# A change to a kernel

A Trainium2 kernel in raw Bass. Each change is traced through the code before it is run; then its result is given, and at the end why.

## The inputs

From the reference program:

~~~python
D_MODEL = 1024
BATCH = 1
SEQ = 256
DEPTH = 2
HEAD_DIM = 64
DIL_PAIRS = ((128, 1), (512, 4), (2048, 16))
N_DIL_GROUPS = len(DIL_PAIRS)
DIL_HEADS_PER_GROUP = 4
DIL_HEADS = N_DIL_GROUPS * DIL_HEADS_PER_GROUP
SB_HEADS = 4
DIL_WIDTH = DIL_HEADS * HEAD_DIM
SB_WIDTH = SB_HEADS * HEAD_DIM
DIL_OUT_WIDTH = DIL_HEADS_PER_GROUP * HEAD_DIM
N_BRANCHES = 2
IN_COLS = 3 * DIL_WIDTH + 3 * SB_WIDTH + N_BRANCHES * D_MODEL
D_FF = 2816
CONV_WIDTH = 3
ROPE_THETA = 500000.0
ROPE_DIM = HEAD_DIM // 4
Q_BLOCK = 128
NORM_EPS = 1e-5
MAX_POS_OFFSET = 4096
MASK_VALUE = -1e30
DEPTH_2 = 1
D_MIX = D_MODEL
GDN_WIDTH = D_MIX // 2
GDN_HEAD_DIM = 128
GDN_HEADS = GDN_WIDTH // GDN_HEAD_DIM
GDN_CHUNK = 64
LRU_WIDTH = D_MIX - GDN_WIDTH
LRU_BLOCKS = 8
LRU_BLOCK_DIM = LRU_WIDTH // LRU_BLOCKS
LRU_C = 8.0
CONV_WIDTH_2 = 4
D_FF_2 = 4 * D_MODEL
EPS = 1e-6
SPLIT_SIZES = (3 * GDN_WIDTH, GDN_WIDTH, GDN_HEADS, GDN_HEADS, LRU_WIDTH, LRU_WIDTH)
IN_COLS_2 = sum(SPLIT_SIZES)
def setup_inputs(seed=0):
    out = dict(first_inputs(seed))
    for name, value in second_inputs(seed + 1).items():
        if name != "x":
            out[name + "_2"] = value
    return out
def setup_inputs(seed=0):
    import zlib
    import numpy as np
    out = dict(_drawn_inputs(seed))
    spreads = {}
    factors = {'conv_b': 3.338,
     'norm_mix_w_2': 3.584,
     'gdn_norm_w_2': 18.183,
     'lru_conv_b_2': 10.263,
     'lru_gate_a_b_2': 200.0,
     'lru_gate_x_b_2': 64.0,
     'norm_mlp_w_2': 11.406,
     'final_norm_w_2': 21.888}
    for name, (base, spread) in spreads.items():
        noise = np.random.default_rng([zlib.crc32(name.encode()), seed]).standard_normal(out[name].shape)
        drawn = base * np.exp(spread * noise) if base else spread * noise
        out[name] = __import__('jax').numpy.asarray(drawn.astype(out[name].dtype))
    for name, factor in factors.items():
        out[name] = (out[name] * factor).astype(out[name].dtype)
    return out
~~~

## The kernel

This version passes the check below. Parts that the changes do not touch are left out, as marked.

~~~python
from contextlib import ExitStack
import numpy as np
import concourse.bass as bass
from concourse import mybir
F32 = mybir.dt.float32
F32R = mybir.dt.float32r
I32 = mybir.dt.int32
ACT = mybir.ActivationFunctionType
ALU = mybir.AluOpType
P = 128
T = 256
NB = T // P
D = 1024
KD = D // P
DEPTH = 2
# ... lines 16 to 25 left out
FF_TILES = FF // P
# ... lines 27 to 30 left out
GH = 4
# ... lines 32 to 64 left out
BANK_SC, BANK_T, BANK_O = 3, 5, 7
Y_ORDER = ((0, 0), (0, 1), (1, 0), (1, 1))
Y_BANKS = (BANK_SC, BANK_SC + 1, BANK_T + 1, BANK_O)
# ... lines 68 to 145 left out
def lru_blocks(a):
    out = np.zeros((P, 2, LT, P), np.float32)
    for n, name in enumerate(("lru_gate_a_w_2", "lru_gate_x_w_2")):
# ... lines 149 to 152 left out
class Slab:
    def __init__(self, n, stage, src, chunks, cols, index):
        self.n, self.stage, self.src, self.chunks, self.cols, self.index = n, stage, src, chunks, cols, index
        self.tiles = []
        self.freed = None
class Plan:
    def __init__(self, w):
# ... lines 160 to 165 left out
        for l in range(DEPTH):
# ... lines 167 to 179 left out
            for half, (f0, n) in enumerate(PARTS1):
# ... lines 181 to 195 left out
        for half, r in (("lru", GH * P), ("gdn", 0)):
            for c in range(4):
                self.add((2, "out", half), w["w_out_2"][0][r:r + LT * P, 256 * c:256 * c + 256], "xs")
        for half, (f0, n) in enumerate(PARTS2):
# ... lines 200 to 205 left out
            for p in range(n // 2):
                r = (f0 + 2 * p) * P
                self.add((2, "down", half), w["w_ff2_2"][0][r:r + 2 * P, :], None)
                self.slabs[-1].freed = ("y_piece", p + 1)
# ... lines 210 to 223 left out
        index = len(self.stages.setdefault(stage, []))
# ... lines 225 to 247 left out
    def place(self):
        self.banks, self.at = [], []
        room = 0
        for t, kind in enumerate(self.kinds):
# ... lines 252 to 268 left out
    def due(self, name, value):
        fresh = value > self.covered.get(name, 0)
        if fresh:
            self.covered[name] = value
        return fresh
# ... lines 274 to 279 left out
SEMS = [
# ... lines 281 to 283 left out
    "x_turned", "x_tile", "square", "sq_added", "xg_full", "xg_hi", "xg_lo", "stat_sum", "var", "rs_guess", "rstd", "rtok_sum", "rtok",
# ... lines 285 to 287 left out
    "hid_hi", "hid_lo",
    "gate_raw", "gate", "ya_gated", "yb_gated", "mixed",
    "a_tile", "a_tap", "a_conv", "a_silu", "a_scaled", "h_tile", "r_tile", "r_square",
    "c_tile", "c_tap", "c_conv", "c_silu", "b_rows", "b_turned", "ba_tile", "lg_tile", "z_tile", "z_silu",
    "d_cum", "d_rows", "d_sum", "d_spread", "d_turned", "d_kk", "d_x0", "d_ax", "d_x", "d_xt", "d_new", "d_state", "d_pred",
    "d_out", "e_beta", "e_rate", "e_shift", "e_log", "e_decay", "e_cum", "e_last", "e_edec", "e_ecum", "e_erow",
# ... lines 294 to 300 stand in the diff
    plan = Plan(w)
    with ExitStack() as ctx:
        S = {n: ctx.enter_context(nc.semaphore(n)) for n in SEMS}
        def sb(name, cols, dt=F32):
            return ctx.enter_context(nc.sbuf_tensor("sb_" + name, [P, cols], dt))[:, :]
        raw = sb("raw", SLOTS * SLAB)
        w_hi = sb("w_hi", SLOTS * SLAB, F32R)
        w_lo = sb("w_lo", SLOTS * SLAB, F32R)
        xt = sb("xt", KD * T)
        xg_hi = sb("xg_hi", KD * T, F32R)
# ... lines 311 to 321 left out
        psum = ctx.enter_context(nc.psum_tensor("psum", [P, 8, 512], F32))
        def C(name, a=0, b=None):
            at, n = CONST_COLS[name]
            return cst[:, at + a:at + (n if b is None else b)]
# ... lines 326 to 336 left out
        def tl(buf, i, n=T):
            return buf[:, i * n:(i + 1) * n]
# ... lines 339 to 371 left out
        gain_rows, y_out = scratch[:, 0:D], scratch[:, D:3 * D]
# ... lines 373 to 376 left out
        def part(buf, s):
            i = s.n % SLOTS
            return buf[:, i * SLAB:i * SLAB + s.chunks * s.cols]
# ... lines 380 to 394 left out
        def xg_parts(i):
            return tl(xg_hi, i), tl(xg_lo, i)
        def hid_parts(first=0):
            return lambda i: (hid_hi(first + i), hid_lo(first + i))
        def by_chunk(buf, s):
            return part(buf, s).rearrange("p (k c) -> p k c", k=s.chunks)
# ... lines 401 to 416 left out
        Y_VAR, Y_GUESS, Y_TMP, Y_RS = (sm(4 + NB * i, NB) for i in range(4))
# ... lines 418 to 454 left out
        def _(eng):
            q = Count()
            eng.dma_start(cst[:, 0:EARLY], consts_d[:, 0:EARLY]).then_inc(S["load_consts"], 16)
            for s in plan.slabs:
                if s.n >= SLOTS:
                    name, value = plan.slabs[s.n - SLOTS].low
                    if q.due(name, value):
                        eng.wait_ge(S[name], value)
                eng.dma_start(by_chunk(raw, s), s.src.rearrange("(k p) c -> p k c", p=P))\
                    .then_inc(S[f"slab_in{s.n % SLOTS}"], 16)
                if s.n == 0:
                    eng.dma_start(par, params_d).then_inc(S["load_params"], 16)
                    for n in range(4):
                        cols = slice(n * 2 * P, (n + 1) * 2 * P)
                        eng.dma_start(x_in.rearrange("p (b d) -> p b d", b=NB)[:, :, cols],
                                      w["x"][0].rearrange("(b p) d -> p b d", p=P)[:, :, cols]).then_inc(S[f"load_x{n}"], 16)
                if s.n == 2:
                    eng.dma_start(COS.bitcast(I32), w["positions"].to_broadcast([P, T])).then_inc(S["load_pos"], 16)
                    eng.dma_start(cst[:, EARLY:], consts_d[:, EARLY:]).then_inc(S["load_rest"], 16)
                if s.stage == (2, "in") and s.index == 3:
                    if q.due("q_tile", 12 * DEPTH):
                        eng.wait_ge(S["q_tile"], 12 * DEPTH)
                    eng.dma_start(l_w, lru_d).then_inc(S["load_lru"], 16)
                if s.stage == (2, "up", 0) and s.index == 3:
                    if q.due("x_tile", KD + 24 * DEPTH + 2 * KD):
                        eng.wait_ge(S["x_tile"], KD + 24 * DEPTH + 2 * KD)
                    if q.due("hid_lo", LO_BEFORE_MLP):
                        eng.wait_ge(S["hid_lo"], LO_BEFORE_MLP)
# ... lines 483 to 490 stand in the diff
        @block.tensor
        def _(pe):
            q = Count()
            def mul(ps, lhsT, rhs, start=True, stop=True):
                return nc.tensor.matmul(ps, lhsT, rhs, start=start, stop=stop, skip_group_check=True)
            def sides(s, t, j):
                c = slice(j * P, j * P + P)
                ps = main_bank(t)[0:s.cols, :] if s.kind == "ba" else main_bank(t)
                return ps, c, lambda a: by_parity(a)[:, j, :] if s.kind == "vd" else a[:, c]
            def main_tile(s, t, j, act, base, k0=0, first=True, last=True, middle=None, chunks=None):
# ... lines 501 to 512 stand in the diff
                if first and chunks[0] == 0 and half == 0 and bank >= RING:
                    for before in plan.banks[bank - RING]:
                        for name, value in plan.readers[before]:
                            if q.due(name, value):
                                pe.wait_ge(S[name], value)
# ... lines 518 to 521 left out
                for k in chunks:
                    if q.due(act[1], base + k0 + k + 1):
                        pe.wait_ge(S[act[1]], base + k0 + k + 1)
                    if middle and k == 3 * s.chunks // 4:
                        middle()
                    starts = first and k == 0
# ... lines 528 to 538 left out
            def low_tile(s, t, j, act, k0=0, last=True, chunks=None):
                chunks = chunks or range(s.chunks)
                name, value = s.low
                if q.due(name, value):
                    pe.wait_ge(S[name], value)
                lo = by_chunk(w_lo, s)
                ps, c, mine = sides(s, t, j)
                for k in chunks:
                    ends = last and k == s.chunks - 1
                    if plan.kinds[t] in plan.WIDE:
                        mm = mul(ps, lo[:, k, c], hid_hi(act[2] + k0 + k), False, ends)
                        continue
                    ah, al = act[0](k0 + k)
                    if s.kind in ("v", "vd"):
                        mm = mul(ps, mine(ah), lo[:, k, :], False, ends)
                    else:
                        mm = mul(ps, lo[:, k, :] if s.kind == "ba" else lo[:, k, c], ah, False, ends)
                if last and chunks[-1] == s.chunks - 1:
                    mm.then_inc(S["main_tile"], 1)
                return mm
            def slab_two(s, act, base, between, amid=lambda i: None):
                for j, t in enumerate(s.tiles):
                    main_tile(s, t, j, act, base, middle=lambda: amid(2 * s.index + j))
                    between(2 * s.index + j)
            def down(stage, base, n):
                for s in plan.stages[stage]:
                    last = s.index % 2 == 1
                    tiles = s.tiles if last else plan.slabs[s.n + 1].tiles
                    for j, t in enumerate(tiles):
# ... lines 568 to 570 left out
            def stat(two=False):
                kinds = 2 if two else 1
                pe.wait_ge(S["sq_added"], q.next("sq_added", (KD - 1) * kinds))
                for n in range(kinds):
                    mul(psum[:, BANK_T + n, 0:T], C("ones"), SUMS[n]).then_inc(S["stat_sum"], 1)
# ... lines 576 to 616 left out
            for l in range(DEPTH):
# ... lines 618 to 653 left out
                def dil_a(pu):
# ... lines 655 to 660 left out
                    for g, (at, keys) in enumerate(((0, T), (T, P), (T + P, P))):
# ... lines 662 to 681 left out
                def dil_c(pu):
# ... lines 683 to 690 left out
                    for i, (g, kb) in enumerate(dil_blocks(qb)):
# ... lines 692 to 697 left out
                for s in plan.stages[(l, "in")]:
# ... lines 699 to 713 left out
                    def between(i):
                        if i == (0 if l else 2):
                            stat()
                        if i == (3 if l else 5):
                            token_factor(2 * l + 1, True)
                    if s.raw:
                        for j in range(2):
                            between(2 * s.index + j)
                    elif s.index == (0 if l else 1):
                        opening(s, xg, xg_base, between)
                    else:
                        slab_two(s, xg, xg_base, between)
# ... lines 726 to 739 left out
                for half, (f0, n) in enumerate(PARTS1):
                    for s in plan.stages[(l, "up", half)]:
                        if half or s.index:
                            slab_two(s, xg, xg_base, lambda i: None)
                        else:
                            opening(s, xg, xg_base, lambda i: None if i else stat())
# ... lines 746 to 773 left out
            def norm_sums(first, src, read):
                if q.due(*read):
                    pe.wait_ge(S[read[0]], read[1])
                for c in range(4):
                    if q.due("e_square", first + c + 1):
                        pe.wait_ge(S["e_square"], first + c + 1)
                    mul(psum[0:8, BANK_O, 0:T], C("pick", 7 - c, 15 - c), tl(src, c), c == 0, c == 3)\
                        .then_inc(S["d_sum"], 1)
            def spread(bank, rows):
                for n, c in enumerate(rows):
# ... lines 784 to 794 left out
            def turn_blocks(bank, src):
                for h in range(GH):
                    for half, rows in enumerate(HALVES):
# ... lines 798 to 803 left out
            def level_ax(lv):
                for b in range(NB):
                    if q.due("e_x", 2 * (lv - 1) + b + 1):
                        pe.wait_ge(S["e_x"], 2 * (lv - 1) + b + 1)
                    for h in range(GH):
# ... lines 809 to 812 left out
                        for half, rows in enumerate(HALVES):
# ... lines 814 to 816 left out
            def level_x(lv):
                for b in range(NB):
# ... lines 819 to 822 left out
                    for h in range(GH):
# ... lines 824 to 827 left out
                        for half, rows in enumerate(HALVES):
# ... lines 829 to 904 left out
                mm.then_inc(S["d_out"], 1)
            def spread_out():
                if q.due("e_rs", 1):
                    pe.wait_ge(S["e_rs"], 1)
                spread(BANK_SC, (0, 1))
# ... lines 910 to 915 stand in the diff
                        if i == 18:
                            turn_x(5)
                            level_ax(6)
                        else:
                            turn_x(i // 3 * 2 - 7)
                            level_ax(i // 3 * 2 - 6)
                    if i in (13, 16):
                        level_x(i // 3 * 2 - 6)
                    if i == 13:
                        norm_sums(0, sq, ("e_kdec", 1))
# ... lines 926 to 933 stand in the diff
                        decay_rows()
                    if i == 7:
                        products_k()
                    if i == 9:
                        first_x(0)
                    if i == 10:
                        level_ax(1)
                    if i in (11, 14, 17):
                        level_x(i // 3 * 2 - 5)
                    if i in (13, 16):
                        turn_x(i // 3 * 2 - 6)
                        level_ax(i // 3 * 2 - 5)
                    if i in (13, 14):
                        products_q(i - 13)
                    if 15 <= i < 19:
                        gate_logits(i - 15)
                    if i == 19:
                        turn_x(6)
                    if i in (19, 20):
                        turn_v(i - 19)
                    if i == 20:
                        new_first()
                    if i == 21:
                        state_behind()
                    if i == 22:
                        predicted()
                    if i == 23:
                        new_second()
                    if i == 24:
                        rule_out()
                    if i == 25:
                        norm_sums(4, o_square, ("e_vtok", 2))
                if s.kind == "ba":
                    for chunks in (range(0, KD - 3), range(KD - 3, KD)):
                        main_tile(s, s.tiles[0], 0, xg, xg_base, chunks=chunks)
                    between(0)
                else:
                    slab_two(s, xg, xg_base, between, amid)
            xg_base += KD
            def residual():
                if q.due("x_tile", X_TOTAL):
                    pe.wait_ge(S["x_tile"], X_TOTAL)
                for n, (b, half) in enumerate(Y_ORDER):
                    for i in range(4):
                        nc.tensor.matmul(psum[:, Y_BANKS[n], i * P:i * P + P], tl(xt, 4 * half + i)[:, b * P:b * P + P],
                                         C("ident"), start=i == 0, stop=False, is_transpose=True, skip_group_check=True)
            def by_token(s, b):
# ... lines 981 to 985 left out
                for half in range(2):
                    c = slice(512 * half, 512 * half + 512)
                    ps = psum[:, Y_BANKS[NB * b + half], :]
                    for k in range(2):
# ... lines 990 to 992 left out
                        ends = s is plan.stages[(2, "down", LAST)][-1] and k == 1
# ... lines 994 to 996 left out
                    if ends:
                        mm.then_inc(S["y_sum"], 1)
                return mm
            for s in plan.stages[(2, "out", "lru")]:
                if s.index == 0:
                    for chunks in (range(0, 2), range(2, LT)):
                        for j, t in enumerate(s.tiles):
                            main_tile(s, t, j, (hid_parts(GH), "hid_lo", GH), hid_base, chunks=chunks)
# ... lines 1005 to 1010 left out
            for half, (f0, n) in enumerate(PARTS2):
                def between(i):
                    if i == half == 0:
                        stat()
                    if i == 4 and half == LAST:
                        residual()
                for s in plan.stages[(2, "up", half)]:
                    if half or s.index:
                        slab_two(s, xg, xg_base, between)
                    else:
                        opening(s, xg, xg_base, between)
# ... lines 1022 to 1025 left out
            for s in pieces[:-2]:
                for b in range(NB):
                    mm = by_token(s, b)
                mm.then_inc(S["y_piece"], 1)
# ... lines 1030 to 1033 left out
        def _(act):
# ... lines 1035 to 1038 left out
            def f(out_, in_, func, **kw):
                return nc.scalar.activation(out_, in_, func, **kw)
            def split(n):
# ... lines 1042 to 1051 left out
                f(part(w_hi, s), part(raw, s), ACT.Copy).then_inc(S["split_hi"], 1)
# ... lines 1053 to 1057 left out
            def square_room(m, kinds=1, n=0):
# ... lines 1059 to 1064 left out
                    if n == kinds - 1:
                        q.next("sq_added", adds)
                        q.next("stat_sum", sums)
                if m >= 2:
                    if q.due("sq_added", q.taken["sq_added"] - adds + kinds * (max(m - 2, 1) - 1) + n + 1):
# ... lines 1070 to 1080 stand in the diff
                f(GUESS, VAR, ACT.Ln).then_inc(S["act_step"], q.one("act_step"))
                act.wait_ge(S["act_step"], q.sent["act_step"])
                f(GUESS, GUESS, ACT.Exp, scale=-0.5).then_inc(S["rs_guess"], 1)
            def hid_high(i, src):
                f(hid_hi(i), src, ACT.Copy).then_inc(S["hid_hi"], 1)
            def first_square(m):
                f(tl(sq, m % 4), tl(xt, m), ACT.Square).then_inc(S["square"], 1)
# ... lines 1088 to 1090 left out
            for m in range(KD):
                if q.due("x_tile", m + 1):
                    act.wait_ge(S["x_tile"], m + 1)
                f(tl(xg_full, m), tl(xt, m), ACT.Copy, scale=col("norm_mix0", m)).then_inc(S["xg_full"], q.one("xg_full"))
# ... lines 1095 to 1099 left out
                for i in range(2 * m - 10, 2 * m - 8 if m < KD - 1 else KD):
                    if i >= 0:
                        act.wait_ge(S["xg_full"], i + 1)
                        f(tl(xg_hi, i), tl(xg_full, i), ACT.Copy).then_inc(S["xg_hi"], 1)
# ... lines 1104 to 1110 left out
            for l in range(DEPTH):
                guess()
                slabs = plan.stages[(l, "in")]
                for s in slabs:
                    tick = s.index - TICK0
                    def sb_tick(h):
# ... lines 1117 to 1123 left out
                        f(log, log, ACT.Exp, scale=-1.0).then_inc(S["act_step"], q.one("act_step"))
# ... lines 1125 to 1130 left out
                    def dil_turned(u):
                        if q.due("dil_turned", 8 * l + u + 1):
                            act.wait_ge(S["dil_turned"], 8 * l + u + 1)
                        f(pT_of(u), psum[:, BANK_T + u % 2, :], ACT.Copy).then_inc(S["dil_pT"], 1)
                    def dil_exp(u):
                        if q.due("dil_masked", 8 * l + u + 1):
                            act.wait_ge(S["dil_masked"], 8 * l + u + 1)
                        f(prob_of(u), prob_of(u), ACT.Exp, scale=-1.0,
                                 bias=dil_bias[:, u:u + 1], accum_out=dil_den[:, u:u + 1]).then_inc(S["dil_exp"], 1)
                    def take(s):
                        if s.kind in ("v", "vd"):
                            first = 0 if s.kind == "v" else NB
                            for j, t in enumerate(s.tiles):
# ... lines 1144 to 1148 left out
                                f(tl(v_tok, j, 1024)[:, v0:v0 + T], main_bank(t), ACT.Copy,
                                  scale=rtok[:, first + j:first + j + 1]).then_inc(S["v_tile"], 1)
# ... lines 1151 to 1169 left out
                    if tick <= 0:
                        take(s)
                        split(s.n + SLOTS)
                        if l == 0 and s.index == 1:
# ... lines 1174 to 1176 left out
                            f(COS, SINR, ACT.Sin, scale=0.5).then_inc(S["sine"], 1)
# ... lines 1178 to 1184 left out
                for i in range(2):
                    f(by_parity(hid_hi(10 + i)), parted(tl(psum[:, BANK_O, :], i)), ACT.Copy).then_inc(S["hid_hi"], 1)
                sbr, sa = plan.stages[(l, "proj")]
                for n, (kind, m) in enumerate(PROJ_ORDER):
# ... lines 1189 to 1206 left out
                for half, (f0, n) in enumerate(PARTS1):
                    for s in plan.stages[(l, "up", half)]:
# ... lines 1209 to 1211 left out
                        for j in range(2):
                            i = f0 + s.index // 2 * 2 + j
                            r = i % 4
                            if s.kind == "fa":
# ... lines 1216 to 1218 left out
                                f(tl(y_conv, r), tl(AB, r, T + 2)[:, 2:], ACT.Identity,
                                         scale=col(f"conv_w{l}", 2 * FF_TILES + i), bias=col(f"conv_b{l}", i))\
# ... lines 1221 to 1251 left out
            def soft_log(dst, src):
                f(dst, src, ACT.Abs).then_inc(S["act_step"], q.one("act_step"))
                act.wait_ge(S["act_step"], q.sent["act_step"])
                f(dst, dst, ACT.Exp, scale=-1.0).then_inc(S["act_step"], q.one("act_step"))
# ... lines 1256 to 1262 left out
            def row_guess():
# ... lines 1264 to 1266 left out
                f(N_GUESS, N_GUESS, ACT.Exp, scale=-0.5).then_inc(S["e_guess"], 1)
# ... lines 1268 to 1275 left out
            def v_token(b):
# ... lines 1277 to 1280 left out
                for h in range(GH):
                    ins = f(tl(v_tk, GH * b + h, P), psum[:, BANK_O, h * P:h * P + P], ACT.Copy,
                            scale=k_norm[:, GH * b + h:GH * b + h + 1])
                ins.then_inc(S["e_vtok"], 1)
            def new_values(b, dst):
# ... lines 1286 to 1289 left out
                for h in range(GH):
                    ins = f(tl(dst, h, P), psum[:, BANK_SC, h * P:h * P + P], ACT.Copy,
                            scale=k_gain[:, GH * b + h:GH * b + h + 1])
                ins.then_inc(S["e_new"], 1)
            def turned_x(lv):
                for b in range(NB):
# ... lines 1296 to 1299 left out
                    if lv == LEVELS - 1:
                        f(whole[HALVES[0], :, HALVES[1]], turned_[HALVES[0]], ACT.Copy).then_inc(S["e_xt"], 1)
                    elif lv == LEVELS - 2:
                        f(whole[HALVES[0], :, HALVES[0]], turned_[HALVES[0]], ACT.Copy)
                        f(whole[HALVES[1], :, HALVES[1]], turned_[HALVES[1]], ACT.Copy).then_inc(S["e_xt"], 1)
                    else:
                        f(tl(XC, b), psum[:, pair(b)[1], 0:T], ACT.Copy).then_inc(S["e_xt"], 1)
            def tap(s):
                act.wait_ge(S["c_tile"], q.next("c_tile", 2))
                for j, t in enumerate(s.tiles):
                    c = s.conv + j
                    lru = c >= 12
                    f(main_bank(t), tl(cbuf, c % 4, T + 3)[:, 3:],
                      ACT.Identity, scale=col("lru_conv", 3 * LT + c - 12) if lru else col("gdn_conv", 36 + c),
                      bias=col("lru_conv_b", c - 12) if lru else zero_col).then_inc(S["c_tap"], 1)
            def silu(s):
                if q.due("c_conv", 2 * s.index):
                    act.wait_ge(S["c_conv"], 2 * s.index)
                for j, t in enumerate(s.tiles):
                    f(tl(qkv, s.conv + j), main_bank(t), ACT.Silu).then_inc(S["c_silu"], 1)
            guess()
            for s in plan.stages[(2, "in")]:
# ... lines 1322 to 1326 left out
                if n == 1:
                    if q.due("ba_tile", 1):
                        act.wait_ge(S["ba_tile"], 1)
                    f(beta.rearrange("p (b c) -> p b c", b=NB), ba_v[:, :, 0:4], ACT.Exp, scale=-1.0).then_inc(S["e_beta"], 1)
# ... lines 1331 to 1353 left out
                    f(GUESS, GUESS, ACT.Exp, scale=-0.5).then_inc(S["rs_guess"], 1)
# ... lines 1355 to 1362 left out
                if n == 4:
                    for b in range(NB):
                        if q.due("d_x0", b + 1):
                            act.wait_ge(S["d_x0"], b + 1)
                        f(tl(XX, b), psum[:, pair(b)[0], 0:T], ACT.Copy).then_inc(S["e_x"], 1)
# ... lines 1368 to 1370 left out
                if n == 5:
# ... lines 1372 to 1376 left out
                    f(k_guess, k_guess, ACT.Exp, scale=-0.5).then_inc(S["e_kguess"], 1)
# ... lines 1378 to 1409 left out
                if n == 10:
# ... lines 1411 to 1417 left out
                    for t in range(LT):
                        f(l_a[t], tl(l_r, t), ACT.Exp, scale=l_rate[:, t:t + 1]).then_inc(S["l_decay"], q.one("l_decay"))
                    if q.due("d_state", 1):
                        act.wait_ge(S["d_state"], 1)
                    f(state, psum[:, BANK_SC + 1, :], ACT.Copy).then_inc(S["e_state"], 1)
                    if q.due("d_xt", last_level):
                        act.wait_ge(S["d_xt"], last_level)
                    for t in range(LT):
                        f(tl(l_t, t), tl(l_r, t), ACT.Tanh, scale=l_rate[:, t:t + 1]).then_inc(S["l_tanh"], q.one("l_tanh"))
# ... lines 1427 to 1431 left out
                if n == 11:
# ... lines 1433 to 1441 left out
                    f(l_scan, l_scan, ACT.Tanh, scale=GELU_C).then_inc(S["l_gelu"], 1)
                    if q.due("l_minus", 1):
                        act.wait_ge(S["l_minus"], 1)
                    f(l_t, l_t, ACT.Sqrt, scale=-1.0).then_inc(S["l_root"], 1)
# ... lines 1446 to 1477 left out
            for half, (f0, n) in enumerate(PARTS2):
# ... lines 1479 to 1490 left out
            for b in range(NB):
                for half in range(2):
                    act.wait_ge(S["y_sum"], NB * b + half + 1)
                    f(tl(sq, half, 512), psum[:, Y_BANKS[NB * b + half], :], ACT.Square, scale=D ** -0.5,
                      accum_out=Y_SUM[half][:, b:b + 1]).then_inc(S["y_square"], 1)
                act.wait_ge(S["y_var"], b + 1)
# ... lines 1497 to 1502 stand in the diff
            v = nc.vector
            def stt(out_, a, scalar, b, op0, op1):
                return v.scalar_tensor_tensor(out=out_, in0=a, scalar=scalar, in1=b, op0=op0, op1=op1)
            def split(n):
                if n >= len(plan.slabs) or plan.slabs[n].low[0] != "split_lo":
# ... lines 1508 to 1513 left out
            def x_low(m, gain):
                dve.wait_ge(S["xg_hi"], q.next("xg_hi"))
                stt(tl(xg_lo, m), tl(xt, m), gain(m), tl(xg_hi, m).bitcast(F32), ALU.mult, ALU.subtract)\
                    .then_inc(S["xg_lo"], 1)
            def x_add(m, t):
                if q.due("main_tile", paired(t)):
                    dve.wait_ge(S["main_tile"], paired(t))
                if plan.kinds[t] == "xs":
                    v.tensor_tensor(tl(xt, m), tl(xt, m), main_bank(t), ALU.add).then_inc(S["x_tile"], 1)
                    return
                bank = whole_bank(t)
                v.tensor_tensor(tl(xt, m), tl(xt, m), bank[:, 0:T], ALU.add).then_inc(S["dve_step"], q.one("dve_step"))
                dve.wait_ge(S["dve_step"], q.sent["dve_step"])
                v.tensor_tensor(tl(xt, m), tl(xt, m), bank[:, T:2 * T], ALU.add).then_inc(S["x_tile"], 1)
            def x_stage(slabs, gain, ahead=2, x_first=False):
                for s in slabs:
                    for j, t in enumerate(s.tiles):
                        m = t - first_tile(slabs)
                        x_add(m, t)
                        if gain and len(slabs) == 4 and s is slabs[2] and j and not x_first:
                            split(slabs[1].n + SLOTS)
                        if gain and m:
                            x_low(m - 1, gain)
                    if not gain:
                        split(s.n + SLOTS)
                    elif s is slabs[-1]:
                        x_low(KD - 1, gain)
# ... lines 1541 to 1545 left out
                    elif s is not slabs[-2] and not (len(slabs) == 4 and s.index == 1):
# ... lines 1547 to 1549 left out
            def newton(var, guess_, tmp, dst, signal):
                v.tensor_tensor(tmp, guess_, guess_, ALU.mult).then_inc(S["dve_step"], q.one("dve_step"))
                dve.wait_ge(S["dve_step"], q.sent["dve_step"])
                stt(tmp, tmp, -0.5, var, ALU.mult, ALU.mult).then_inc(S["dve_step"], q.one("dve_step"))
                dve.wait_ge(S["dve_step"], q.sent["dve_step"])
                stt(dst, tmp, 1.5, guess_, ALU.add, ALU.mult).then_inc(S[signal], q.one(signal))
# ... lines 1556 to 1573 left out
            def angles():
# ... lines 1575 to 1587 left out
                for c in TWO_PI:
                    stt(COSR, SIN, -c, COSR, ALU.mult, ALU.add).then_inc(S["dve_step"], q.one("dve_step"))
# ... lines 1590 to 1605 left out
            for m in range(KD):
                if q.due("x_turned", m + 1):
                    dve.wait_ge(S["x_turned"], m + 1)
                v.tensor_copy(tl(xt, m), turned(m)).then_inc(S["x_tile"], 1)
                if 4 <= m < 7:
                    add_square(m - 3)
            for m in range(KD):
                dve.wait_ge(S["xg_hi"], q.next("xg_hi"))
                v.tensor_tensor(tl(xg_lo, m), tl(xg_full, m), tl(xg_hi, m).bitcast(F32), ALU.subtract).then_inc(S["xg_lo"], 1)
# ... lines 1615 to 1623 left out
            for l in range(DEPTH):
                def sb_loss(h):
# ... lines 1626 to 1628 left out
                    stt(loss, psum[:, BANK_SC + h % 2, 0:384], 0.0, log_of(h), ALU.max, ALU.add)\
# ... lines 1630 to 1634 left out
                def sb_min(h):
                    if q.due("sb_exponent", 4 * l + h + 1):
                        dve.wait_ge(S["sb_exponent"], 4 * l + h + 1)
                    stt(attn_of(h), psum[:, BANK_SC + h % 2, 0:384], 0.0, C("sb_mask"), ALU.min, ALU.add)\
# ... lines 1639 to 1654 left out
                for s in slabs:
                    tick = s.index - TICK0
                    def take(s):
                        for j, t in enumerate(s.tiles):
                            i = 2 * s.index + j
                            ps = main_bank(t)
                            if s.kind == "s":
                                if q.due("main_tile", paired(t)):
                                    dve.wait_ge(S["main_tile"], paired(t))
                                stt(tl(s_t, i), ps, HEAD ** -0.5 if i < 2 else 1.0, RSTD, ALU.mult, ALU.mult)\
# ... lines 1665 to 1722 left out
                for n, (kind, m) in enumerate(PROJ_ORDER):
# ... lines 1724 to 1747 left out
                for half, (f0, n) in enumerate(PARTS1):
                    for s in plan.stages[(l, "up", half)]:
# ... lines 1750 to 1757 left out
                        for j, t in enumerate(s.tiles):
# ... lines 1759 to 1767 left out
                        for j in range(2):
                            i = f0 + s.index // 2 * 2 + j
                            r = i % 4
                            if s.kind == "fa":
                                dve.wait_ge(S["a_tap"], q.next("a_tap"))
                                dve.wait_ge(S["dve_step"], q.sent["dve_step"])
                                for tap in (1, 0):
                                    ins = stt(tl(y_conv, r), tl(AB, r, T + 2)[:, tap:tap + T],
# ... lines 1776 to 1786 left out
                    gain = None
                    if last:
                        gain = (lambda m: col(f"norm_mix{l + 1}", m)) if l < DEPTH - 1 else (lambda m: gfg2[:, m:m + 1])
                    x_stage(plan.stages[(l, "down", half)], gain, 1 if last and l == DEPTH - 1 else 2)
# ... lines 1791 to 1798 left out
            stt(VAR, psum[:, BANK_T + 1, 0:T], 1.0 / D, TMP, ALU.mult, ALU.add).then_inc(S["var"], q.one("var"))
# ... lines 1800 to 1824 left out
            def convolve(s):
                dve.wait_ge(S["c_tap"], q.next("c_tap", 2))
                for j, t in enumerate(s.tiles):
# ... lines 1828 to 1831 left out
                    for tap in (2, 1, 0):
                        g = col("lru_conv", tap * LT + c - 12) if lru else col("gdn_conv", tap * 12 + c)
                        ins = stt(tl(lru_x, c - 12) if lru and not tap else dst, tl(cbuf, c % 4, T + 3)[:, tap:tap + T], g, dst,
# ... lines 1835 to 1845 left out
            def row_var():
# ... lines 1847 to 1849 left out
                stt(N_VAR, psum[0:8, BANK_O, 0:T], 1.0 / P, N_VAR, ALU.mult, ALU.add).then_inc(S["e_var"], 1)
# ... lines 1851 to 1853 left out
            def key_gain():
# ... lines 1855 to 1866 left out
                stt(k_gain, beta, 1.0, k_norm2, ALU.add, ALU.mult).then_inc(S["dve_step"], q.one("dve_step"))
# ... lines 1868 to 1876 left out
            def log_decay():
                if q.due("e_log", 1):
                    dve.wait_ge(S["e_log"], 1)
                stt(decay, shift, 0.0, logs, ALU.max, ALU.add).then_inc(S["dve_step"], q.one("dve_step"))
# ... lines 1881 to 1883 left out
                stt(decay.rearrange("p (b c) -> p b c", b=NB), decay.rearrange("p (b c) -> p b c", b=NB), -1.0,
# ... lines 1885 to 1894 left out
            def differences():
# ... lines 1896 to 1903 left out
                for b in range(NB):
                    if b and q.due("e_erow", 1):
                        dve.wait_ge(S["e_erow"], 1)
                    for h in range(GH):
                        ins = stt(mat(MM, b, h), psum[:, pair(b)[1], h * P:h * P + P], cum[:, 4 * b + h:4 * b + h + 1],
                                  C("sb_mask", 0, P), ALU.subtract, ALU.add)
                    ins.then_inc(S["e_diff"], 1)
            def matrix_a():
                for b in range(NB):
# ... lines 1913 to 1916 left out
                    for h in range(GH):
                        ins = stt(mat(AT, b, h), psum[:, pair(b)[0], h * P:h * P + P], k_gain[:, GH * b + h:GH * b + h + 1],
# ... lines 1919 to 1935 left out
            def level_mask(lv):
                for b in range(NB):
                    dve.wait_ge(S["d_ax"], q.next("d_ax"))
                    if q.due("e_masked", NB):
                        dve.wait_ge(S["e_masked"], NB)
                    if lv == LEVELS - 1:
                        v.tensor_scalar(kept(b)[HALVES[1], :], psum[HALVES[1], pair(b)[0], 0:T], -1.0, None, ALU.mult)\
                            .then_inc(S["e_mm"], 1)
                        continue
                    v.tensor_tensor(heads(kept(b)[:, 0:P], 32), heads(psum[:, pair(b)[0], 0:P], 32),
                                    C(f"neg_level{lv}").unsqueeze(1).to_broadcast([P, GH, 32]), ALU.mult)\
                        .then_inc(S["e_mm"], 1)
# ... lines 1948 to 1973 left out
            def second_rest():
# ... lines 1975 to 1982 left out
                for h in range(GH):
                    ins = stt(tl(r_tok, h, P), psum[:, BANK_T, h * P:h * P + P], ecum[:, h:h + 1],
                              tl(v_tk, GH + h, P), ALU.mult, ALU.add)
                ins.then_inc(S["e_r"], 1)
            def final_gain(first, count):
                for m in range(first, first + count):
                    stt(tl(xt, m), tl(xt, m), col("norm_final", m), RSTD2, ALU.mult, ALU.mult)\
# ... lines 1990 to 1997 left out
            def one_minus():
                if q.due("l_square", LT):
                    dve.wait_ge(S["l_square"], LT)
                stt(l_t, l_r, 1.0, l_t, ALU.add, ALU.mult).then_inc(S["l_minus"], 1)
            def unit_out():
                if q.due("l_gelu", 1):
                    dve.wait_ge(S["l_gelu"], 1)
                stt(l_scan, l_scan, 1.0, lru_g, ALU.add, ALU.mult).then_inc(S["dve_step"], q.one("dve_step"))
# ... lines 2006 to 2012 left out
                for t in range(LT + 2):
# ... lines 2014 to 2016 left out
                    if 1 <= t <= LT:
                        dve.wait_ge(S["dve_step"], scanned + t)
                        stt(tl(l_scan, t - 1), tl(l_scan, t - 1), 0.5, tl(l_r, t - 1), ALU.mult, ALU.mult)\
# ... lines 2020 to 2024 left out
            for s in slabs:
# ... lines 2026 to 2039 left out
                if n == 4:
                    convolve(slabs[3])
                    level_mask(1)
                    split(slabs[3].n + SLOTS)
                    continue
                if n == 5:
# ... lines 2046 to 2050 left out
                    level_mask(2)
                    convolve(s)
                    continue
                if n == 6:
                    level_add(2)
                    query_eps()
                    split(slabs[4].n + SLOTS)
                if n == 7:
# ... lines 2059 to 2068 stand in the diff
                    second_rest()
                    split(slabs[10].n + SLOTS)
                    one_minus()
                    gelu_cubic()
                if n == 12:
                    unit_out()
# ... lines 2075 to 2091 left out
                if n == 6:
                    level_mask(3)
# ... lines 2094 to 2099 left out
                    dve.wait_ge(S["rs_guess"], q.next("rs_guess"))
                    newton(RSTD2, GUESS, TMP, RSTD2, "dve_step")
                    level_add(4)
                    split(slabs[6].n + SLOTS)
                if n == 8:
# ... lines 2105 to 2110 stand in the diff
                    split(s.n + SLOTS)
            slabs = plan.stages[(2, "out", "lru")]
            for s in slabs:
                n = s.index
                x_add(2 * n, s.tiles[0])
                if n != 2:
                    x_add(2 * n + 1, s.tiles[1])
                if n == 0:
# ... lines 2119 to 2123 left out
                    for h in range(GH):
                        stt(tl(z_t, h), psum[:, BANK_T + h // 2, (h % 2) * T:(h % 2) * T + T], col("gdn_norm"), tl(z_t, h),
# ... lines 2126 to 2142 left out
            for half, (f0, n) in enumerate(PARTS2):
                for s in plan.stages[(2, "up", half)]:
                    for j, t in enumerate(s.tiles):
# ... lines 2146 to 2150 left out
                        stt(tl(y_conv, i % 4), main_bank(t), 0.0, RSTD, ALU.max, ALU.mult)\
# ... lines 2152 to 2156 left out
                if half < LAST:
                    x_stage(plan.stages[(2, "down", half)], None)
            for s in plan.stages[(2, "down", LAST)]:
                split(s.n + SLOTS)
            if q.due("load_rows", 16):
# ... lines 2162 to 2176 stand in the diff
            g = nc.gpsimd
            def split(stage, first=0, end=None):
                for s in plan.stages[stage][first:end]:
                    if s.low[0] == "pool_lo":
                        if q.due("split_hi", s.n + 1 - RAWS):
# ... lines 2182 to 2269 left out
~~~

## The check

Each version is built for the chip and then run in the instruction-level simulator with its race detector on. The run must end, and the outputs must be finite and agree with the reference within bounds. A version can fail by a data race, a semaphore race, a deadlock, NaN or inf, wrong values, a read of memory that it has not written, or a refusal by the build. The simulator fills memory that was never written with NaN and refuses most reads of bytes that still belong to an earlier tile.

## Change 1, to the kernel above

~~~diff
--- before.py
+++ after.py
@@ -294,7 +294,7 @@
     "e_diff", "e_exp", "e_masked", "e_ksum", "e_kvar", "e_kguess", "e_nk", "e_gain", "e_square", "e_qeps", "e_var", "e_guess", "e_rs", "e_vtok", "e_kdec", "e_r", "e_qdec",
     "e_at", "e_xt0", "e_x", "e_mm", "e_xt", "e_new", "e_state", "e_og", "e_h",
     "l_log", "l_rate", "l_logits", "l_gates", "l_square", "l_gsquare", "l_gated", "l_decay", "l_tanh", "l_minus", "l_root", "l_cubic", "l_gelu", "l_h",
-    "y_piece", "y_sum", "y_square", "y_var", "y_guess", "y_rs", "y_tile",
+    "y_piece", "y_sum", "y_square", "y_var", "y_guess", "y_rs", "y_gained", "y_tile", "y_late",
     "dve_step", "act_step", "pool_step",
 ]
 def build(nc, w, consts_d, params_d, lru_d, out):
@@ -483,8 +483,8 @@
                     eng.dma_start(gain_rows, w["final_norm_w_2"].unsqueeze(0).to_broadcast([P, D]))\
                         .then_inc(S["load_rows"], 16)
             for n, (b, half) in enumerate(Y_ORDER):
-                if q.due("y_tile", n + 1):
-                    eng.wait_ge(S["y_tile"], n + 1)
+                name = "y_late" if half else "y_tile"
+                eng.wait_ge(S[name], b + 1)
                 eng.dma_start(out[0, b * P:(b + 1) * P, half * 512:(half + 1) * 512],
                               tl(y_out, n, 512)).then_inc(S["stored"], 16)
             eng.wait_ge(S["stored"], 16 * len(Y_ORDER))
@@ -501,12 +501,14 @@
                 high_tile(s, t, j, act, base, k0, first, middle, chunks)
                 return low_tile(s, t, j, act, k0, last, chunks)
             def opening(s, act, base, between):
-                for chunks in (range(0, KD - 3), range(KD - 3, KD)):
+                first, rest = range(0, KD - 3), range(KD - 3, KD)
+                for chunks in (first, rest):
                     for j, t in enumerate(s.tiles):
                         high_tile(s, t, j, act, base, chunks=chunks)
-                for j, t in enumerate(s.tiles):
-                    low_tile(s, t, j, act)
-                    between(2 * s.index + j)
+                    for j, t in enumerate(s.tiles):
+                        low_tile(s, t, j, act, chunks=chunks)
+                        if chunks is rest:
+                            between(2 * s.index + j)
             def high_tile(s, t, j, act, base, k0=0, first=True, middle=None, chunks=None):
                 chunks = chunks or range(s.chunks)
                 bank, half = plan.at[t]
@@ -910,6 +912,8 @@
                 spread(BANK_SC + 1, (2, 3)).then_inc(S["d_spread"], 1)
             for s in plan.stages[(2, "in")]:
                 def amid(i):
+                    if i == 2:
+                        stat(True)
                     if i == 10:
                         first_x(1)
                     if i in (12, 15, 18):
@@ -926,8 +930,6 @@
                     if i == 19:
                         level_x(6)
                 def between(i):
-                    if i == 0:
-                        stat(True)
                     if i == 3:
                         turn_b()
                     if i == 4:
@@ -1070,11 +1072,14 @@
                         act.wait_ge(S["sq_added"], q.taken["sq_added"] - adds + kinds * (max(m - 2, 1) - 1) + n + 1)
             def prep(m, gain, square_gain=None):
                 act.wait_ge(S["x_tile"], q.next("x_tile"))
+                if square_gain:
+                    f(tl(xg_hi, m), tl(xt, m), ACT.Copy, scale=gain(m)).then_inc(S["xg_hi"], 1)
                 for n in range(2 if square_gain else 1):
                     square_room(m, 2 if square_gain else 1, n)
                     kw = {} if n == 0 else {"scale": square_gain(m)}
                     f(tl(sq, 2 * n + m % 2), tl(xt, m), ACT.Square, **kw).then_inc(S["square"], 1)
-                f(tl(xg_hi, m), tl(xt, m), ACT.Copy, scale=gain(m)).then_inc(S["xg_hi"], 1)
+                if not square_gain:
+                    f(tl(xg_hi, m), tl(xt, m), ACT.Copy, scale=gain(m)).then_inc(S["xg_hi"], 1)
             def guess():
                 act.preload_act_table_set(LOGEXP)
                 act.wait_ge(S["var"], q.next("var"))
@@ -1497,6 +1502,10 @@
                 f(Y_GUESS[:, b:b + 1], Y_VAR[:, b:b + 1], ACT.Ln).then_inc(S["act_step"], q.one("act_step"))
                 act.wait_ge(S["act_step"], q.sent["act_step"])
                 f(Y_GUESS[:, b:b + 1], Y_GUESS[:, b:b + 1], ACT.Exp, scale=-0.5).then_inc(S["y_guess"], 1)
+                act.wait_ge(S["y_gained"], NB * b + NB)
+                act.wait_ge(S["y_rs"], b + 1)
+                f(tl(y_out, NB * b + 1, 512), tl(y_out, NB * b + 1, 512), ACT.Copy, scale=Y_RS[:, b:b + 1])\
+                    .then_inc(S["y_late"], 1)
         @block.vector
         def _(dve):
             q = Count()
@@ -2059,10 +2068,7 @@
                     attend(1)
                     level_mask(4)
                     decayed_q()
-                if n == 8:
-                    level_mask(5)
                 if n == 9:
-                    level_mask(6)
                     unit_rate()
                     level_add(6)
                 if n == 11:
@@ -2105,6 +2111,8 @@
                     level_add(5)
                 if s.kind in ("conv", "lconv"):
                     convolve(s)
+                if n in (7, 8):
+                    level_mask(n - 2)
                 if n in (9, 10):
                     final_gain(4 * (n - 9), 4)
                 if n != 10:
@@ -2162,15 +2170,19 @@
                 dve.wait_ge(S["load_rows"], 16)
             for b in range(NB):
                 one = slice(b, b + 1)
+                for half in range(2):
+                    n = NB * b + half
+                    dve.wait_ge(S["y_sum"], n + 1)
+                    v.tensor_tensor(tl(y_out, n, 512), psum[:, Y_BANKS[n], :], tl(gain_rows, half, 512), ALU.mult)\
+                        .then_inc(S["y_gained"], 1)
                 dve.wait_ge(S["y_square"], NB * b + NB)
                 stt(Y_VAR[:, one], Y_SUM[0][:, one], EPS2, Y_SUM[1][:, one], ALU.add, ALU.add).then_inc(S["y_var"], 1)
                 dve.wait_ge(S["y_guess"], b + 1)
                 newton(Y_VAR[:, one], Y_GUESS[:, one], Y_TMP[:, one], Y_RS[:, one], "y_rs")
                 dve.wait_ge(S["y_rs"], q.sent["y_rs"])
-                for half in range(2):
-                    n = NB * b + half
-                    stt(tl(y_out, n, 512), psum[:, Y_BANKS[n], :], Y_RS[:, one], tl(gain_rows, half, 512),
-                        ALU.mult, ALU.mult).then_inc(S["y_tile"], 1)
+                n = NB * b
+                dve.wait_ge(S["y_gained"], n + 1)
+                v.tensor_scalar(tl(y_out, n, 512), tl(y_out, n, 512), Y_RS[:, one], None, ALU.mult).then_inc(S["y_tile"], 1)
         @block.gpsimd
         def _(pool):
             q = Count()
~~~

### Trace

1. The hunks in order.
- SEMS: adds `y_gained`, `y_late`.
- Store queue: the wait before each store becomes `y_tile` (half 0) or `y_late` (half 1) at `b + 1`; touches `y_out`, `stored`.
- `opening` on PE: `low_tile` runs per chunk range; touches main banks, `w_lo`, `main_tile`, `between`.
- Stage `(2, "in")` on PE: `stat(True)` moves from `between(0)` to `amid(2)`; touches `sq_added`, `stat_sum`, banks 5 and 6.
- `prep` on ACT: the `xg_hi` copy moves before the squares when `square_gain` is set; touches `xg_hi`, `sq`, `square`.
- ACT tail: a new in-place scaling of `y_out` tile `NB * b + 1`; touches `y_gained`, `y_rs`, `Y_RS`, `y_late`.
- DVE: `level_mask(5)` and `level_mask(6)` move behind `convolve(s)` at `n` 7 and 8; touches `d_ax`, `e_mm`, `pair(b)` banks.
- DVE tail: new PSUM reads of `Y_BANKS[n]` behind `y_sum`, and a `tensor_scalar` on tile `NB * b`; touches `gain_rows`, `y_out`, `y_gained`, `y_tile`.

2. Stores. `NB` = 2, and `Y_ORDER` gives n = 0..3 for (0,0), (0,1), (1,0), (1,1). Store 0 waits `y_tile >= 1`, store 1 `y_late >= 1`, store 2 `y_tile >= 2`, store 3 `y_late >= 2`. DVE raises `y_tile` once per b on tile `NB * b` (0, then 2). ACT raises `y_late` once per b on tile `NB * b + 1` (1, then 3). Each semaphore has one producer engine, and the increment sits on the last writer of the tile being stored. Counts and tiles match.

3. `opening`. With `KD` = 8 the ranges are 0..4 and 5..7. Does `main_tile` still rise once per tile? The line `if last and chunks[-1] == s.chunks - 1` fires only when the range ends at chunk 7, so only in `rest`, once for each of the tiles in order. `ends` is likewise true only at k = 7. Does a later `start` clear a partial sum? `starts = first and k == 0` is confined to the first high pass, and `low_tile` passes `False`. The new order is high 0..4, low 0..4, high 5..7, low 5..7, so every start precedes every accumulation as before. `low_tile` reads `ah` for chunks the high pass has already waited for.

4. Can the earlier wait on `s.low` in `opening` deadlock? PE now waits for the slab's low split before chunks 5..7. The `xg_lo` increments come from DVE and depend on `xg_hi` from ACT, not on PE's progress in this slab; `main_tile` had not risen at that point in the old order either. PE therefore owes nothing between the old and the new position of the wait, so no new cycle forms.

5. `stat(True)` at `amid(2)`. The `ba` slab calls `main_tile` without `middle`, then `between(0)`. The next slab, index 1, goes through `slab_two`, whose first tile calls `amid(2 * 1 + 0)` at `k == 3 * s.chunks // 4`, once. So `stat` runs once, partway into the next tile. It writes banks `BANK_T` = 5 and 6, and its wait `q.next("sq_added", 14)` is still the next one taken. Does DVE block PE on the way? PE needs `xg_lo` up to chunk 5 and the slab's `split_hi` before `amid(2)`. `xg_lo` was already needed in full for the `ba` tile. The place of the ACT split relative to `guess()` and the main-bank layout lie in left-out lines.

6. `prep` with `square_gain`. The copy to `xg_hi` keeps the wait `act.wait_ge(S["x_tile"], q.next("x_tile"))` ahead of it. It loses the `square_room` waits on `sq_added`, which guard `sq`. The old readers of `xg_hi` tile m are PE matmuls of the up stage. MATMULs complete in program order (the Trainium skill, "PSUM — Partial Sum Buffer"), and the down matmuls behind `x_tile` come later, so that overwrite is covered by `x_tile`. `xg_hi` still rises once per m.

7. `level_mask(n - 2)`. At n = 7 this is level 5, after `level_add(4)`; at n = 8 it is level 6, after `level_add(5)`. The order mask 4, add 4, mask 5, add 5, mask 6, add 6 is kept, so `q.next("d_ax")` takes the same values. On PE, `i // 3 * 2 - 5` gives `level_ax(5)` at `between(16)`, and `amid(18)` gives `level_ax(6)`. DVE now blocks for `level_ax(5)` at the end of slab 7. PE reaches `between(16)` after `level_x(4)` at `amid(16)` and needs slab 8's low split; the splits visible nearby, `slabs[6].n + SLOTS`, precede the new wait. `split(s.n + SLOTS)` for slab 7 is now behind the mask, and whether that slab is needed before tile 16 depends on `SLOTS`, which is left out. The visible lines show no cycle.

8. New ACT scaling. For b = 0 it waits `y_gained >= 2` and `y_rs >= 1`; for b = 1, `y_gained >= 4` and `y_rs >= 2`. Tile 1 is written by the second DVE multiply, and `Y_RS[:, 0:1]` by `newton` with signal `y_rs`. Both operands are fp32 in SBUF with a `[P, 1]` scale, which is legal. DVE raises `y_gained` and `y_rs` for b without needing anything ACT does after this point, so the waits are met. DVE's `tensor_scalar` waits `y_gained >= n + 1` and `y_rs`, which closes its same-engine read after write. The product is sum × gain × `Y_RS`, the same value up to rounding.

9. New DVE PSUM reads. `gain_rows` is covered by `load_rows`, and there is one PSUM input per instruction. `Y_BANKS` = (3, 4, 6, 7). Who else touches these banks, and what orders them? ACT runs
`act.wait_ge(S["y_sum"], NB * b + half + 1)` and then
`f(tl(sq, half, 512), psum[:, Y_BANKS[NB * b + half], :], ACT.Square, ...)`.
DVE now runs `dve.wait_ge(S["y_sum"], n + 1)` and then `v.tensor_tensor(..., psum[:, Y_BANKS[n], :], ...)`. For b = 0, half 0, both engines wait `y_sum >= 1` and both read all 128 partitions of bank 3. For half 1 both wait for 2 and read bank 4; for b = 1 they wait for 3 and 4 and read banks 6 and 7.

10. Does another wait separate them? In the old code the DVE read stood after `dve.wait_ge(S["y_square"], NB * b + NB)`, so ACT had finished both banks. That wait now comes after the two new reads. ACT's square for bank 3 has no wait on `y_gained`; its first such wait is at the end of trip b = 0. On DVE, the work just ahead is the splits and `load_rows`, neither raised by these squares. For b = 1, ACT's waits cover `y_gained >= 2` only, that is banks 3 and 4, and DVE's cover `y_square >= 2` only. All four pairs are unordered, and one increment releases both sides. The Trainium skill, "PSUM — Partial Sum Buffer", states that two engines on one bank and quadrant collide even when both only read, ScalarE against VectorE included, with an error raised and wrong data read. This is a PSUM bank conflict.

11. Weighing. The missing order in steps 9 and 10 exists on every schedule and is fully visible in the printed lines. A deadlock from the moves in steps 5 and 7 would be met earlier, but it rests on left-out lines and no visible cycle supports it. Steps 2, 3, 4, 6 and 8 close. The forecast is that the run reaches the tail and the race detector reports the ACT `Square` and the DVE `tensor_tensor` on bank 3.

Verdict before the run: it fails with a data race (chance of passing: 10 in 100).

### Result

The version failed with a data race.

~~~text
PsumBankConflict: PSUM bank conflict (core 0): Activation READ(psum) and the earlier DVE READ(psum) both use PSUM bank 3, partitions 0-31, and nothing orders them: the earlier instruction is DVE instruction #1181 and engine Activation is only synchronized with DVE instructions through #1180.
Prior Instruction I-13349 : DVE TensorTensor wait:S[y_sum]>=1 out=[dt.float32@sb_scratch_set+1024:[[14976, 128], [1, 512]]] in=[dt.float32@psum_set+1536:[[4096, 128], [1, 512]], dt.float32@sb_scratch_set:[[14976, 128], [1, 512]]] op=AluOpType.mult  update:S[y_gained]++1
Current Instruction I-10977 : ACT Activation wait:S[y_sum]>=1 out=[dt.float32@sb_sq_set:[[1024, 128], [1, 512]], dt.float32@sb_small_set:[[144, 128], [1, 1]]] in=[dt.float32@psum_set+1536:[[4096, 128], [1, 512]], 0, 0.03125, 0] func=ActivationFunctionType.Square  update:S[y_square]++1
~~~

## Trying a fix

Steps 9 and 10 found this fault. DVE #1181 (`TensorTensor`, `y_gained`) and the ACT `Square` (`y_square`) both wait only `y_sum>=1` and read bank 3, and ACT knows DVE only through #1180. The same gap holds for banks 4, 6 and 7.

~~~diff
--- before.py
+++ after.py
@@ -2173,5 +2173,5 @@
                 for half in range(2):
                     n = NB * b + half
-                    dve.wait_ge(S["y_sum"], n + 1)
+                    dve.wait_ge(S["y_square"], n + 1)
                     v.tensor_tensor(tl(y_out, n, 512), psum[:, Y_BANKS[n], :], tl(gain_rows, half, 512), ALU.mult)\
                         .then_inc(S["y_gained"], 1)
~~~

Each `y_square` increment sits on the `Square` that reads bank `Y_BANKS[n]`, itself behind `y_sum >= n + 1`, so the multiply follows both ACT's read and PE's writes. ACT's four squares wait on no later DVE product: trip 1 needs only `y_gained >= 2` and `y_rs >= 1`, so no cycle forms. The count reaches 4. The remaining risk is a fault in the new scaling or stores that the conflict hid; both were traced and close. Chance of passing: 90 in 100.

The patched version passed the check.

The run confirms that the four squares and four multiplies are now ordered, and the check finds no other fault behind the conflict; the patched version was not run on a chip. The patch cures the fault: each multiply follows the square of its own bank, and within a trip the first multiply may still run beside the second square, which reads another bank. ACT could wait on `y_gained` before each square instead. "needs only `y_gained >= 2` and `y_rs >= 1`" is false: trip 1 also follows `y_var >= 1`, without harm.

## Why change 1 failed

The deciding rule comes from the Trainium skill, "PSUM — Partial Sum Buffer": two engines must not touch one bank and quadrant at once, even if both only read. By that page a chip would be harmed when the reads overlap: a `PSUM_COLLISION` error and mostly wrong data (not run on a chip). Before the change, the DVE reads of these banks stood behind `dve.wait_ge(S["y_square"], NB * b + NB)`.

The trace in hindsight. Steps 9 and 10 decided it, and both hold. Step 5 miscounts, without effect on the verdict: `middle()` runs at `k == 3 * s.chunks // 4`, which is 6 for eight chunks, after the wait for `base + k0 + k + 1`, so PE needs the activations up to chunk 6, not chunk 5. Step 3's claim that every start precedes every accumulation holds only bank by bank: where the two tiles have a bank each, the second tile's chunk 0 follows chunks 1..4 of the first tile, as in the old order. Step 6 names only PE matmuls as old readers of `xg_hi`, but DVE's `x_low` reads it too; that read precedes the `xg_lo` increment which PE awaits, so the step's conclusion stands. The conflicts on banks 4, 6 and 7 follow from the code, but no run reported them, since the report names bank 3 alone. Steps 5 and 7 rested on left-out lines (main-bank layout, `SLOTS`), and step 4 assumed the place of the low split. The results settle the doubt about a deadlock: the failing run reached the tail, and the patched version keeps all of those moves and passed.

To carry over. When a PSUM read is moved earlier in a raw Bass kernel, list every engine that touches that bank and check that some wait on a completion semaphore, on either side, or a barrier that drains both engines, orders each pair of accesses by different engines to one bank and quadrant. A wait shared on the matmul's semaphore releases both readers together, and reads of one bank and quadrant by two engines collide when they overlap.
